# A change to a kernel

A Trainium2 kernel in raw Bass. Each change is traced through the code before it is run; then its result is given, and at the end why.

## The inputs

From the reference program:

~~~python
D_MODEL = 1024
BATCH = 1
SEQ = 512
DEPTH = 1
HEAD_DIM = 64
A_Q_HEADS = 6
A_KV_HEADS = 2
A_GROUPS = A_Q_HEADS // A_KV_HEADS
B_Q_HEADS = 6
B_KV_HEADS = 2
B_GROUPS = B_Q_HEADS // B_KV_HEADS
M_HEADS = 4
N_MEM = 256
GRID_W = 64
Q_BLOCK = 128
WINDOW = 128
ROPE_THETA = 10000.0
N_BRANCHES = 3
N_EXPERTS = 32
TOP_K = 4
D_EXPERT = D_MODEL
SWIGLU_ALPHA = 1.702
SWIGLU_LIMIT = 7.0
MOE_BLOCK = 128
EPS = 1e-6
A_Q = A_Q_HEADS * HEAD_DIM
A_KV = A_KV_HEADS * HEAD_DIM
B_Q = B_Q_HEADS * HEAD_DIM
B_KV = B_KV_HEADS * HEAD_DIM
M_Q = M_HEADS * HEAD_DIM
GATE_W = N_BRANCHES * D_MODEL
IN_WIDTH = A_Q + 2 * A_KV + B_Q + 2 * B_KV + M_Q + GATE_W
kernel_name = "hybrid_gated_gqa_window_memory_moe_encoder"
_drawn_inputs = setup_inputs
def setup_inputs(seed: int = 0) -> dict:
    key = jax.random.key(seed)
    ks = jax.random.split(key, 24)
    f32 = jnp.float32
    w = lambda k, shape, fan_in: jax.random.normal(k, shape, f32) * fan_in ** -0.5
    gain = lambda k, shape: 1.0 + 0.02 * jax.random.normal(k, shape, f32)
    small = lambda k, shape, sc: sc * jax.random.normal(k, shape, f32)
    L = DEPTH
    return {
        "x": jax.random.normal(ks[0], (BATCH, SEQ, D_MODEL), f32),
        "mem": jax.random.normal(ks[1], (BATCH, N_MEM, D_MODEL), f32),
        "norm_mix": gain(ks[2], (L, D_MODEL)),
        "w_in": w(ks[3], (L, D_MODEL, IN_WIDTH), D_MODEL),
        "q_norm_a": gain(ks[4], (L, HEAD_DIM)),
        "k_norm_a": gain(ks[5], (L, HEAD_DIM)),
        "sink_b": small(ks[6], (L, B_Q_HEADS), 0.5),
        "norm_mem": gain(ks[7], (L, D_MODEL)),
        "w_mem_kv": w(ks[8], (L, D_MODEL, 2 * M_Q), D_MODEL),
        "w_branch_a": w(ks[9], (L, A_Q, D_MODEL), A_Q),
        "w_branch_b": w(ks[10], (L, B_Q, D_MODEL), B_Q),
        "w_branch_m": w(ks[11], (L, M_Q, D_MODEL), M_Q),
        "w_out": w(ks[12], (L, D_MODEL, D_MODEL), D_MODEL),
        "norm_ffn": gain(ks[13], (L, D_MODEL)),
        "w_router": w(ks[14], (L, D_MODEL, N_EXPERTS), D_MODEL),
        "b_router": small(ks[15], (L, N_EXPERTS), 0.01),
        "w_gate_up": w(ks[16], (L, N_EXPERTS, D_MODEL, 2 * D_EXPERT), D_MODEL),
        "b_gate_up": small(ks[17], (L, N_EXPERTS, 2 * D_EXPERT), 0.02),
        "w_down": w(ks[18], (L, N_EXPERTS, D_EXPERT, D_MODEL), D_EXPERT),
        "b_down": small(ks[19], (L, N_EXPERTS, D_MODEL), 0.02),
        "norm_final": gain(ks[20], (D_MODEL,)),
    }
def setup_inputs(seed=0):
    import zlib
    import numpy as np
    out = dict(_drawn_inputs(seed))
    spreads = {}
    factors = {'norm_mix': 3.018,
     'q_norm_a': 6.422,
     'k_norm_a': 7.023,
     'sink_b': 61.576,
     'norm_mem': 5.471,
     'b_gate_up': 18.361,
     'b_down': 21.312,
     'norm_final': 8.678,
     'norm_ffn': 4.428,
     'b_router': 6.634}
    for name, (base, spread) in spreads.items():
        noise = np.random.default_rng([zlib.crc32(name.encode()), seed]).standard_normal(out[name].shape)
        drawn = base * np.exp(spread * noise) if base else spread * noise
        out[name] = __import__('jax').numpy.asarray(drawn.astype(out[name].dtype))
    for name, factor in factors.items():
        out[name] = (out[name] * factor).astype(out[name].dtype)
    return out
~~~

## The kernel

This version passes the check below. Parts that the changes do not touch are left out, as marked.

~~~python
from contextlib import ExitStack
import numpy as np
import concourse.bass as bass
from concourse import mybir
ALU = mybir.AluOpType
ACT = mybir.ActivationFunctionType
AX_X = mybir.AxisListType.X
F32 = mybir.dt.float32
F32R = mybir.dt.float32r
BF16 = mybir.dt.bfloat16
I32 = mybir.dt.int32
U32 = mybir.dt.uint32
P = 128
D = 1024
SEQ = 512
TB = SEQ // P
KD = D // P
N_MEM = 256
MB = N_MEM // P
HD = 64
N_Q = 6
GROUPS = 3
M_HEADS = 4
GRID_W = 64
EPS = 1e-6
SCALE = HD ** -0.5
MASKED = -1e30
N_EXP = 32
TOP_K = 4
ALPHA = 1.702
LIMIT = 7.0
SLOTS = 96
MAX_JOBS = (SEQ * TOP_K + N_EXP * (SLOTS - 1)) // SLOTS + 1
MOST_BLOCKS = -(-SEQ // SLOTS)
MIN_PAIRS = SEQ * TOP_K // SLOTS // 2
NJ = MAX_JOBS + MAX_JOBS % 2 + 1
CHOICES = TB * TOP_K
LIMIT_SIG = LIMIT * ALPHA
QA, KA, VA = 0, 384, 512
QB, KB, VB = 640, 1024, 1152
QM, GATES = 1280, 1536
COLS = 512
UNIT = KD * COLS
W_ROPE = 4 * TB * HD
def constants():
    pos = np.arange(SEQ, dtype=np.int32)
    def cos_sin(p, d):
        inv = np.float32(10000.0) ** (-np.arange(0, d, 2, dtype=np.float32) / np.float32(d))
        ang = p.astype(np.float32)[:, None] * inv[None, :].astype(np.float32)
        c, s = np.cos(ang), np.sin(ang)
        return np.concatenate([c, c], 1), np.concatenate([-s, s], 1)
# ... lines 52 to 58 left out
    for t in range(TB):
        cols[:, t] = t * P + p
    cols[:, 4] = SEQ + p + 1
    cols[:, 6] = p
    cols[:, 7] = 1.0
    before = (p[:, None] < p[None, :]).astype(np.float32)
    counter = np.broadcast_to(p[None, :].astype(np.float32), (P, P))
    mask_prev = np.where(p[None, :] >= p[:, None], 0.0, MASKED)
    mask_next = np.where(p[None, :] <= p[:, None], 0.0, MASKED)
    fixed = np.concatenate([np.eye(P), counter, cols, before, mask_prev, mask_next], 1)
    return np.ascontiguousarray(fixed.astype(np.float32)), np.ascontiguousarray(rope.astype(np.float32))
class Tally:
    def __init__(self, eng, sem, start=0):
        self.eng, self.sem, self.n = eng, sem, start
    def inc(self, ins):
        ins.then_inc(self.sem, 1)
        self.n += 1
    def link(self, ins):
        self.inc(ins)
        self.eng.wait_ge(self.sem, self.n)
def encoder_kernel(nc, x, mem, norm_mix, w_in, q_norm_a, k_norm_a, sink_b, norm_mem, w_mem_kv,
# ... lines 80 to 82 left out
    with ctx:
        KIB = 1024
        base = -(-nc.sbuf_base // 32) * 32
        ctx.enter_context(nc.sbuf_tensor("whole_sbuf", [P, (nc.sbuf_usable_end - base - 64) // 4], F32))
        def sb(name, shape, dt, at):
            return nc.alloc_sbuf_tensor_at(name, shape, dt, offset=base + at)
        def sem(name):
            return ctx.enter_context(nc.semaphore(name))
# ... lines 91 to 99 left out
        probs = sb("probs", [P, TB, COLS], F32, 120 * KIB)
        y_hi = sb("y_hi", [P, KD, SEQ], F32R, 96 * KIB)
        y_lo = sb("y_lo", [P, KD, SEQ], F32R, 112 * KIB)
        h_hi = sb("h_hi", [P, KD, SEQ], F32R, 128 * KIB)
        h_lo = sb("h_lo", [P, KD, SEQ], F32R, 144 * KIB)
        mem_hi = sb("mem_hi", [P, KD, N_MEM], F32R, 160 * KIB)
        mem_lo = sb("mem_lo", [P, KD, N_MEM], F32R, 168 * KIB)
        y_t = sb("y_t", [P, KD, SEQ], F32, 160 * KIB)
        kv_mem = sb("kv_mem", [P, MB, COLS], F32, 166 * KIB)
        merged = sb("merged", [P, TB, D], F32, 160 * KIB)
        h2 = sb("h2", [P, TB, D], F32, 160 * KIB)
        bias_f = sb("bias_f", [96, 3 * D], F32, 176 * KIB)
        q_t = sb("q_t", [P, N_Q, SEQ], F32, 176 * KIB)
        k_t = sb("k_t", [P, SEQ], F32, 188 * KIB)
        probs_t = sb("probs_t", [P, TB, SEQ], F32, 190 * KIB)
        rope_sb = sb("rope_sb", [P, 2, TB, HD], F32, 190 * KIB)
        rope_cos = sb("rope_cos", [P, 512], F32, 194 * KIB)
# ... lines 117 to 126 left out
        def small(name, shape, dt):
            nonlocal at
            t = sb(name, shape, dt, at)
            size = int(np.prod(shape[1:])) * (2 if dt == BF16 else 4)
            at += -(-size // 32) * 32
            return t
# ... lines 133 to 160 left out
        before = small("before", [P, P], F32)
# ... lines 162 to 192 left out
        A_AT = (96, 104, 64, 72, 80, 88, 32, 40, 48, 56, 144, 152)
# ... lines 194 to 197 left out
        xt_lo = sb("xt_lo", [P, KD, SLOTS], F32R, 163 * KIB)
        xg = [sb(f"xg{i}", [SLOTS, D], F32, (166 + 4 * i) * KIB) for i in range(2)]
        at_hi = sb("at_hi", [P, KD, SLOTS], F32R, 174 * KIB)
        at_lo = sb("at_lo", [P, KD, SLOTS], F32R, 177 * KIB)
        sg_sb = sb("sg_sb", [SLOTS, D], F32, 180 * KIB)
        act_sb = sb("act_sb", [SLOTS, D], F32, 184 * KIB)
        y_sb = sb("y_sb", [SLOTS, D], F32, 188 * KIB)
        at = 192 * KIB
        job_table = small("job_table", [1, 2, 64], I32)
# ... lines 207 to 213 left out
        no_rows = small("no_rows", [SLOTS, 1], I32)
        gather_row = small("gather_row", [SLOTS, 2], I32)
        sum_row = small("sum_row", [SLOTS, 2], I32)
        job_hot_b = small("job_hot_b", [96, NJ], BF16)
# ... lines 218 to 224 left out
        ps = ctx.enter_context(nc.psum_tensor("ps", [P, 8, 512], F32))
        h2_rows = nc.dram_tensor("h2_rows", (SEQ + SLOTS, D), F32).ap()
        x_rows = nc.dram_tensor("x_rows", (SEQ + SLOTS, D), F32).ap()
# ... lines 228 to 261 left out
        qk_low = sem("qk_low")
        qk_high = sem("qk_high")
        score_ps = sem("score_ps")
        max_ready = sem("max_ready")
        exp_done = sem("exp_done")
        sink_done = sem("sink_done")
        probs_ready = sem("probs_ready")
        pt_ps = sem("pt_ps")
        pt_done = sem("pt_done")
        y_ps = sem("y_ps")
        y_done = sem("y_done")
        y_hi_done = sem("y_hi_done")
        y_lo_done = sem("y_lo_done")
        gate_done = sem("gate_done")
        gated_done = sem("gated_done")
        merge_done = sem("merge_done")
        mt_ps = sem("mt_ps")
        m_hi_done = sem("m_hi_done")
        m_lo_done = sem("m_lo_done")
        x2_done = sem("x2_done")
        sq2_done = sem("sq2_done")
        ms2_ready = sem("ms2_ready")
        rt2_ready = sem("rt2_ready")
        h2_done = sem("h2_done")
        h2t_ps = sem("h2t_ps")
        h2t_a = sem("h2t_a")
        h2t_d = sem("h2t_d")
        lt_ps = sem("lt_ps")
        lt_sb = sem("lt_sb")
        lg_ps = sem("lg_ps")
        rows_out = sem("rows_out")
        top_ready = sem("top_ready")
        top_exp = sem("top_exp")
        chosen_ready = sem("chosen_ready")
        place_ps = sem("place_ps")
        blocks_ready = sem("blocks_ready")
        blocks_ps = sem("blocks_ps")
        hot_ready = sem("hot_ready")
        hot_ps = sem("hot_ps")
        vals_ready = sem("vals_ready")
        slots_ps = sem("slots_ps")
        hot_b_ready = sem("hot_b_ready")
        limits_ready = sem("limits_ready")
        table_ready = sem("table_ready")
        slots_ready = sem("slots_ready")
        xg_in = [sem(f"xg_in{i}") for i in range(2)]
        x_ps = sem("x_ps")
        xt_hi_done = sem("xt_hi_done")
        xt_lo_done = sem("xt_lo_done")
        expert_gu_ready = sem("expert_gu_ready")
        expert_dn_ready = sem("expert_dn_ready")
        under_limit = sem("under_limit")
        sg_ready = sem("sg_ready")
        l_ready = sem("l_ready")
        gs_ready = sem("gs_ready")
        act_ready = sem("act_ready")
        at_ps = sem("at_ps")
        at_hi_done = sem("at_hi_done")
        at_lo_done = sem("at_lo_done")
        y_ready = sem("y_ready")
        gate_kept = sem("gate_kept")
        added = sem("added")
        marked = sem("marked")
        rows_kept = sem("rows_kept")
        xf_in = [sem(f"xf_in{t}") for t in range(TB)]
        fgain_in = sem("fgain_in")
        fsq_done = sem("fsq_done")
        fms_ready = sem("fms_ready")
        frt_ready = sem("frt_ready")
        out_ready = sem("out_ready")
        out_done = sem("out_done")
        w_in_k = w_in[0].rearrange("(k p) n -> p k n", p=P)
        w_kv_k = w_mem_kv[0].rearrange("(k p) n -> p k n", p=P)
        w_out_k = w_out[0].rearrange("(k p) n -> p k n", p=P)
        def kview(t, k, n):
            return t[:, 0:k * n].rearrange("p (k n) -> p k n", k=k)
        def unit_parts(u):
            r = kview(raw[u % 2], KD, COLS)
            if u < 3:
                return [(r, w_in_k[:, :, u * COLS:(u + 1) * COLS])]
            if u == 3:
                return [(r, w_kv_k)]
            if u >= 16:
                return [(r, w_out_k[:, :, (u - 16) * COLS:(u - 15) * COLS])]
            half, branch = (u - 4) // 2 // 3, (u - 4) // 2 % 3
            if u % 2 == 0:
                c = GATES + branch * D + half * COLS
                return [(r, w_in_k[:, :, c:c + COLS])]
            n = slice(half * COLS, (half + 1) * COLS)
            if branch == 2:
                return [(r[:, 0:2, :], w_branch_m[0].rearrange("(k p) n -> p k n", p=P)[:, :, n])]
            w = (w_branch_a, w_branch_b)[branch][0].rearrange("(g j d) n -> g d j n", g=2, d=HD)
            return [(r[HD * g:HD * (g + 1), 0:GROUPS, :], w[g][:, :, n]) for g in range(2)]
        UNITS = 18
        BANK = [0 if u == 3 else 4 * (u % 2) for u in range(18)]
        UNIT_K = [KD] * 4 + [KD, 3, KD, 3, KD, 2] * 2 + [KD, KD]
        UNIT_TB = [TB, TB, TB, MB] + [TB] * 14
        GEMMS = [0]
# ... lines 360 to 365 left out
        def halves(u):
            mid = (UNIT_K[u] + 1) // 2
            return ((0, mid), (mid, UNIT_K[u]))
        def split_high(act, u):
            if u >= 2:
                act.wait_ge(gemm_ps, GEMMS[u - 1])
            for a, b in halves(u):
                act.wait_ge(*((first_in, 16) if u == a == 0 else (raw_in[u % 2], RAW_BASE[u])))
                nc.scalar.activation(wh[u % 2][:, a * COLS:b * COLS], raw[u % 2][:, a * COLS:b * COLS],
                                     ACT.Copy).then_inc(wh_done, 1)
        def split_low(dve, u, parts=(0, 1)):
            for n in parts:
                a, b = halves(u)[n]
                dve.wait_ge(wh_done, 2 * u + n + 1)
                nc.vector.tensor_tensor(wl[u % 2][:, a * COLS:b * COLS], raw[u % 2][:, a * COLS:b * COLS],
                                        wh[u % 2][:, a * COLS:b * COLS].bitcast(F32), ALU.subtract).then_inc(wl_done, 1)
        HEADS = [("a", GROUPS * g + j, g, j) for g in range(2) for j in range(GROUPS)]
        HEADS += [("m", m // 2 + GROUPS * (m % 2), m % 2, 6 + m // 2) for m in range(M_HEADS)]
        HEADS += [("b", GROUPS * g + j, g, GROUPS + j) for g in range(2) for j in range(GROUPS)]
        NH = len(HEADS)
        FIRST = {n: "amb".index(HEADS[n][0]) for n in range(NH) if n == 0 or HEADS[n][0] != HEADS[n - 1][0]}
        FIRST_B = M_HEADS + N_Q
        WIDTH = {"m": N_MEM, "a": SEQ, "b": 3 * P}
        PAIRS = (GROUPS, M_HEADS // 2, GROUPS)
        PREP_BANKS = [0, 4, 7, 11]
        PREP_LOW = [0, 4, 7, 11]
        PREP_HIGH = [0, 3, 5, 8]
        def window(qb):
            lo, hi = max(qb - 1, 0), min(qb + 2, TB)
            return lo, hi, lo - (qb - 1)
        wgu = w_gate_up[0].rearrange("e (k p) n -> e p k n", p=P)
        wdn = w_down[0].rearrange("e (k p) n -> e p k n", p=P)
        DN_PARTS = KD // 2
        PARTS, A_SLOTS, H_SLOTS = KD + DN_PARTS, 12, 8
        H_LEAD, LOW_LEAD = 8, 7
        W1, G1 = 2 * UNITS, GEMMS[UNITS]
        def value(i, per_pair, plus):
            return i * (2 * per_pair) + plus
        def stream(b, p):
            return KD + b * PARTS + p
        def wait_raw(eng, i, m):
            eng.wait_ge(part_in[m % A_SLOTS], i * 32 + 16 * (m // A_SLOTS + 1))
        def wait_high(eng, i, m):
            eng.wait_ge(wh_done, i * (2 * PARTS) + (W1 + m + 1))
        def wait_low(eng, i, m):
            eng.wait_ge(wl_done, i * (2 * PARTS) + (W1 + m + 1))
        def wait_part(eng, i, m):
            eng.wait_ge(gemm_ps, i * (2 * PARTS) + (G1 + m + 1))
        block = ctx.enter_context(nc.Block())
        @block.sync
        def _(sp):
# ... lines 417 to 419 left out
            def load_unit(u):
                if u >= 2:
                    sp.wait_ge(wl_done, 2 * (u - 1))
                for dst, src in unit_parts(u):
                    sp.dma_start(dst, src).then_inc(raw_in[u % 2], 16)
# ... lines 425 to 450 left out
            def load_gu(e, m, k):
                sp.dma_start(a_w[m % A_SLOTS][:], wgu[e, :, k, :]).then_inc(part_in[m % A_SLOTS], 16)
            def load_dn(e, m, q):
                sp.dma_start(a_w[m % A_SLOTS][:].rearrange("p (k n) -> p k n", k=2), wdn[e, :, 2 * q:2 * q + 2, :]).then_inc(part_in[m % A_SLOTS], 16)
            for k in (0, 1):
                load_gu(0, k, k)
            for n in range(2):
                sp.wait_ge(wl_done, 2 * (UNITS - 1 + n))
                for k in (2 + 2 * n, 3 + 2 * n):
                    load_gu(0, k, k)
            sp.dma_start(h2_rows[SEQ:SEQ + SLOTS, :], x[0, 0:SLOTS, :]).then_inc(rows_out, 16)
            sp.wait_ge(gemm_ps, GEMMS[UNITS - 1])
            for k in (6, 7):
# ... lines 464 to 473 left out
            with sp.Fori(0, pairs_but_one) as i:
                for b in range(2):
                    e_gu = sp.value_load(job_table[0:1, 0, bass.ds(i * 2 + b + 1, 1)], min_val=0, max_val=N_EXP - 1)
                    e_dn = sp.value_load(job_table[0:1, 0, bass.ds(i * 2 + b, 1)], min_val=0, max_val=N_EXP - 1)
                    for k in range(KD):
                        wait_part(sp, i, stream(b, k) - A_SLOTS)
                        load_gu(e_gu, stream(b, k), k)
                    for q in range(DN_PARTS):
                        wait_part(sp, i, stream(b, KD + q) - A_SLOTS)
                        load_dn(e_dn, stream(b, KD + q), q)
            e_last = [sp.value_load(job_table[0:1, 0, bass.ds(pairs_but_one * 2 + b, 1)], min_val=0, max_val=N_EXP - 1) for b in range(2)]
            for p in range(PARTS + DN_PARTS):
                m = stream(0, p)
# ... lines 487 to 492 left out
            sp.dma_start(final_gain[:], norm_final.rearrange("(a n) -> a n", a=1).to_broadcast([P, D])).then_inc(fgain_in, 16)
            sp.wait_ge(added, pairs_but_one * 32 + 48)
            for t in range(TB):
                sp.dma_start(xf[:, t, :], x_rows[t * P:(t + 1) * P, :]).then_inc(xf_in[t], 16)
# ... lines 497 to 501 left out
        def _(act):
# ... lines 503 to 521 left out
            def take_mem():
                for q in range(KD // 2):
                    act.wait_ge(tr_ps, KD + q + 1)
                    for k in (2 * q, 2 * q + 1):
                        ins = nc.scalar.activation(mem_hi[:, k, :], ps[:, 4 + q, (k % 2) * N_MEM:(k % 2 + 1) * N_MEM], ACT.Identity,
                                                   scale=gains[:, KD + k:KD + k + 1])
                    ins.then_inc(h_hi_done, 1)
            def take_proj(u, pieces, row=0):
                for t in range(UNIT_TB[u]):
                    if u == 0 and t == 2:
                        take_mem()
                    act.wait_ge(gemm_ps, GEMMS[u] + t + 1)
                    for dst, a, b in pieces(t):
                        src, n = ps[:, BANK[u] + t, a:b], b - a
                        if n == N_Q * HD:
                            dst = dst.rearrange("p (j g d) -> p g j d", g=2, d=HD)
                            src = src.rearrange("p (g j d) -> p g j d", g=2, d=HD)
                        ins = nc.scalar.activation(dst, src, ACT.Copy, scale=row_rstd[:, row + t:row + t + 1])
                    ins.then_inc(proj_done, 1)
# ... lines 541 to 548 left out
            def prepare(b):
                for j in range(PAIRS[b]):
                    act.wait_ge(qk_ps, PREP_BANKS[b] + j + 1)
                    nc.scalar.activation(q_t[0:HD, j, :], ps[0:HD, 4 + j, :], ACT.Copy).then_inc(qk_low, 1)
                act.wait_ge(qk_ps, PREP_BANKS[b + 1])
                nc.scalar.activation(k_t[:], ps[:, 4 + PAIRS[b], :], ACT.Copy).then_inc(qk_low, 1)
# ... lines 555 to 568 left out
            def take_probs_t(n):
                kind = HEADS[n][0]
                if n:
                    act.wait_ge(y_ps, n)
                for qb in range(TB):
                    act.wait_ge(pt_ps, TB * n + qb + 1)
                    lo, hi = window(qb)[:2] if kind == "b" else (0, WIDTH[kind] // P)
                    nc.scalar.activation(probs_t[:, lo:hi, qb * P:(qb + 1) * P],
                                         ps[:, 4 + qb % 2, 0:(hi - lo) * P].rearrange("p (c q) -> p c q", q=P),
                                         ACT.Copy).then_inc(pt_done, 1)
            def take_y(n):
                half, chunk = HEADS[n][2:]
                act.wait_ge(y_ps, n + 1)
                nc.scalar.activation(y_t[HD * half:HD * (half + 1), chunk, :], ps[HD * half:HD * (half + 1), 6 + n % 2, :],
                                     ACT.Copy).then_inc(y_done, 1)
# ... lines 584 to 604 left out
            def take_merged(ks):
                for k in ks:
                    act.wait_ge(mt_ps, k + 1)
                    nc.scalar.activation(h_hi[:, k, :], ps[:, k, :], ACT.Copy).then_inc(m_hi_done, 1)
# ... lines 609 to 620 left out
            def square(t):
                act.wait_ge(x2_done, TB + t + 1)
                if t:
                    act.wait_ge(sq2_done, t)
                nc.scalar.activation(ps[:, 2:4, :], x2[:, t, :].rearrange("p (a n) -> p a n", a=2), ACT.Square,
                                     accum_out=row_ss[:, t:t + 1]).then_inc(sq2_done, 1)
                act.wait_ge(ms2_ready, t + 1)
                nc.scalar.activation(row_rt[:, t:t + 1], row_ms[:, t:t + 1], ACT.Sqrt).then_inc(rt2_ready, 1)
            def take_h2(t):
                act.wait_ge(h2t_ps, t + 1)
                if t:
                    act.wait_ge(lt_ps, t)
                nc.scalar.activation(h2_t[:, 0:4, :], ps[:, 0, :].rearrange("p (k m) -> p k m", k=4),
                                     ACT.Copy).then_inc(h2t_a, 1)
            def moe_high(i, m):
                wait_raw(act, i, m)
                if m >= H_SLOTS or not isinstance(i, int):
                    wait_part(act, i, m - H_SLOTS)
                nc.scalar.activation(h_w[m % H_SLOTS][:], a_w[m % A_SLOTS][:], ACT.Copy).then_inc(wh_done, 1)
# ... lines 640 to 655 left out
            def of_two_banks(n):
                return ps[:, n:n + 2, 0:4 * SLOTS]
            def name_gu(j):
                nc.scalar.activation(expert_gu[:], job_hot_b[:, bass.ds(j, 1)].to_broadcast([96, SLOTS]), ACT.Copy).then_inc(expert_gu_ready, 1)
            def name_dn(j):
                nc.scalar.activation(expert_dn[:], job_hot_b[:, bass.ds(j, 1)].to_broadcast([96, SLOTS]), ACT.Copy).then_inc(expert_dn_ready, 1)
            def take_xt(j):
                act.wait_ge(x_ps, j + 1)
                nc.scalar.activation(xt_hi[:].rearrange("p (h k) m -> p h (k m)", h=2), of_two_banks(6), ACT.Copy).then_inc(xt_hi_done, 1)
            def take_act(j):
                act.wait_ge(at_ps, j + 1)
                nc.scalar.activation(at_hi[:].rearrange("p (h k) m -> p h (k m)", h=2), of_two_banks(6), ACT.Copy).then_inc(at_hi_done, 1)
            def sigmoid(j):
                nc.scalar.activation(sg_sb[:].rearrange("p (h n) -> p h n", h=2), ps[0:SLOTS, 0:2, :], ACT.Relu, bias=limits[0:SLOTS, 0:1],
                                     scale=-1.0).then_inc(under_limit, 1)
                act.wait_ge(under_limit, j + 1)
                nc.scalar.activation(sg_sb[:], sg_sb[:], ACT.Sigmoid, bias=limits[0:SLOTS, 1:2], scale=-ALPHA).then_inc(sg_ready, 1)
            def keep_gate(j, b):
                nc.scalar.activation(y_gate[:, b:b + 1], slot_gates[:, bass.ds(j, 1)], ACT.Copy).then_inc(gate_kept, 1)
            def take_y(j, b):
                act.wait_ge(gate_kept, j + 1)
                act.wait_ge(added, j * 16 + 16)
                nc.scalar.activation(y_sb[:].rearrange("p (h n) -> p h n", h=2), ps[0:SLOTS, 4:6, :], ACT.Copy,
                                     scale=y_gate[:, b:b + 1]).then_inc(y_ready, 1)
            for m in (4, 5):
# ... lines 681 to 728 left out
            name_dn(pairs_but_one * 2 + 1)
            take_act(pairs_but_one * 2 + 1)
            take_y(pairs_but_one * 2, 0)
            keep_gate(pairs_but_one * 2 + 1, 1)
            wait_part(act, pairs_but_one, stream(0, PARTS + DN_PARTS - 1))
            take_y(pairs_but_one * 2 + 1, 1)
            for t in range(TB):
                act.wait_ge(xf_in[t], 16)
                nc.scalar.activation(ps[:, 2 * t:2 * t + 2, :], xf[:, t, :].rearrange("p (a n) -> p a n", a=2), ACT.Square,
                                     accum_out=f_ss[:, t:t + 1]).then_inc(fsq_done, 1)
                act.wait_ge(fms_ready, t + 1)
                nc.scalar.activation(f_rt[:, t:t + 1], f_ms[:, t:t + 1], ACT.Sqrt).then_inc(frt_ready, 1)
        @block.gpsimd
        def _(pool):
            step = Tally(pool, pool_chain)
            pool.dma_start(band[:, 0:2, :], fixed[:, 3 * P + 8:5 * P + 8].rearrange("p (a n) -> p a n", a=2)).then_inc(band_in, 16)
            pool.dma_start(ident_b[:], fixed[:, 0:P]).then_inc(band_in, 16)
            nc.gpsimd.memset(ones[:], 1.0)
            nc.gpsimd.memset(band[:, 2, :], MASKED).then_inc(ones_ready, 1)
            for g in range(3):
                rows = slice(N_EXP * g, N_EXP * (g + 1))
                pool.dma_start(bias_f[rows, 0:2 * D], b_gate_up[0]).then_inc(bias_in, 16)
                pool.dma_start(bias_f[rows, 2 * D:3 * D], b_down[0]).then_inc(bias_in, 16)
            pool.wait_ge(bias_in, 96)
            def to_parts(rows):
                step.inc(nc.gpsimd.tensor_copy(bias_gu[rows, :], bias_f[rows, 0:2 * D]))
                step.link(nc.gpsimd.tensor_copy(bias_down[rows, :], bias_f[rows, 2 * D:3 * D]))
            def take_off(rows):
                step.inc(nc.gpsimd.tensor_tensor(bias_f[rows, 0:2 * D], bias_f[rows, 0:2 * D], bias_gu[rows, :], ALU.subtract))
                step.link(nc.gpsimd.tensor_tensor(bias_f[rows, 2 * D:3 * D], bias_f[rows, 2 * D:3 * D], bias_down[rows, :],
                                                  ALU.subtract))
            to_parts(slice(0, 96))
            for lo in (32, 64):
                take_off(slice(lo, lo + 32))
                to_parts(slice(lo, lo + 32))
            take_off(slice(64, 96))
            to_parts(slice(64, 96))
            nc.gpsimd.memset(q_t[:], 0.0).then_inc(q_zero, 1)
            def mark(n):
                pool.wait_ge(marked, n)
                nc.gpsimd.tensor_tensor(mark_sb[:], ones[0:1, 0:1], ones[0:1, 0:1], ALU.mult).then_inc(marked, 1)
            def keep_row(row, j):
                nc.gpsimd.tensor_tensor(row, slot_rows[:, bass.ds(j, 1)], no_rows[:], ALU.add).then_inc(rows_kept, 1)
            def gather(s):
                nc.gpsimd.indirect_dma_start(out=xg[s][:], out_offset=None, in_=h2_rows,
                                             in_offset=bass.IndirectOffsetOnAxis(ap=gather_row[:, s:s + 1], axis=0)).then_inc(xg_in[s], 16)
            def add_rows(s):
                nc.gpsimd.indirect_dma_start(out=x_rows, out_offset=bass.IndirectOffsetOnAxis(ap=sum_row[:, s:s + 1], axis=0),
                                             in_=y_sb[:], in_offset=None, compute_op=ALU.add).then_inc(added, 16)
            pool.dma_start(x_rows[SEQ:SEQ + SLOTS, :], x[0, 0:SLOTS, :]).then_inc(added, 16)
            pool.wait_ge(rows_out, 16 * (1 + 2 * TB))
            nc.gpsimd.memset(limits[:, 0:1], LIMIT)
            nc.gpsimd.memset(limits[:, 1:2], LIMIT_SIG).then_inc(limits_ready, 1)
            nc.gpsimd.memset(no_rows[:], 0).then_inc(marked, 1)
            nc.gpsimd.memset(mark_sb[:], 0.0).then_inc(marked, 1)
            pool.wait_ge(marked, 2)
            pool.wait_ge(slots_ready, 1)
            for j in range(2):
                keep_row(gather_row[:, j:j + 1], j)
                pool.wait_ge(rows_kept, j + 1)
                gather(j)
            pool.wait_ge(x_ps, 1)
            keep_row(gather_row[:, 0:1], 2)
            pool.wait_ge(rows_kept, 3)
            gather(0)
            pairs_but_one = pool.value_load(job_table[0:1, 1, 1:2], min_val=MIN_PAIRS - 1, max_val=NJ // 2 - 1)
            def scatter(j, b):
                pool.wait_ge(y_ready, j + 2)
                pool.wait_ge(added, j * 16 + 16)
                mark(j * 3 + 4)
                add_rows(b)
            with pool.Fori(0, pairs_but_one) as i:
                for b in range(2):
                    j = i * 2 + b
                    pool.wait_ge(x_ps, j + 2)
                    mark(j * 3 + 2)
                    keep_row(gather_row[:, 1 - b:2 - b], j + 3)
                    keep_row(sum_row[:, b:b + 1], j)
                    pool.wait_ge(rows_kept, j * 2 + 5)
                    mark(j * 3 + 3)
                    gather(1 - b)
                    scatter(j, b)
            for b in range(2):
                j = pairs_but_one * 2 + b
                mark(j * 3 + 2)
                keep_row(sum_row[:, b:b + 1], j)
                pool.wait_ge(rows_kept, pairs_but_one * 4 + 4 + b)
                mark(j * 3 + 3)
                scatter(j, b)
            pool.wait_ge(added, pairs_but_one * 32 + 48)
            pool.wait_ge(xg_in[0], pairs_but_one * 16 + 32)
        @block.vector
        def _(dve):
            step = Tally(dve, dve_chain)
            dve.wait_ge(tr_ps_gain, 1)
            nc.vector.tensor_copy(gains[:], ps[:, 0, 0:2 * KD]).then_inc(gains_ready, 1)
            dve.wait_ge(gains_ready, 1)
            for k in range(KD):
                dve.wait_ge(h_hi_done, k + 1)
                nc.vector.scalar_tensor_tensor(out=h_lo[:, k, :], in0=ps[:, k, :], scalar=gains[:, k:k + 1],
                                               in1=h_hi[:, k, :].bitcast(F32), op0=ALU.mult, op1=ALU.subtract).then_inc(h_lo_done, 1)
            split_low(dve, 0)
            split_low(dve, 1)
            dve.wait_ge(sq_done, TB + MB)
            nc.vector.tensor_scalar(row_ms[:, 0:6], row_ss[:, 0:6], 1.0 / D, EPS, ALU.mult, ALU.add).then_inc(ms_ready, 1)
            dve.wait_ge(rt_ready, 1)
            nc.vector.reciprocal(row_rstd[:, 0:6], row_rt[:, 0:6]).then_inc(rstd_ready, 1)
# ... lines 836 to 845 left out
            step.link(nc.vector.tensor_tensor(squares[:], proj[:, :, 0:COLS], proj[:, :, 0:COLS], ALU.mult))
            step.link(nc.vector.tensor_reduce(head_ss[:], squares[:].rearrange("p t (h d) -> p (t h) d", d=HD), AX_X, ALU.add))
            nc.vector.tensor_scalar(head_ss[:], head_ss[:], 1.0 / HD, EPS, ALU.mult, ALU.add).then_inc(ms_ready, 1)
            dve.wait_ge(rt_ready, 2)
            step.link(nc.vector.reciprocal(head_ss[:], head_rt[:]))
# ... lines 851 to 858 left out
            def rotate(t, c0, table, by_cos, by_sin, groups):
# ... lines 860 to 868 left out
                dve.wait_ge(dve_chain, step.n)
                total = nc.vector.tensor_tensor(v, by_cos[:], by_sin[:], ALU.add)
                if table is rope_b and t == TB - 1:
                    total.then_inc(rope_done, 1)
                else:
                    step.link(total)
            for t in range(TB):
                rotate(t, QA, rope_sb, rope_cos, rope_sin, 2)
            nc.vector.tensor_scalar(sinks8[:], sinks[:].rearrange("p (h a) -> p h a", a=1).to_broadcast([P, N_Q, TB]), 1.0 / SCALE, None,
                                    ALU.mult).then_inc(rope_done, 1)
            split_low(dve, 3)
            split_low(dve, 4)
            def prepare(b):
                for j in range(PAIRS[b]):
                    dve.wait_ge(qk_ps, PREP_BANKS[b] + j + 1)
                    nc.vector.tensor_copy(q_t[HD:P, GROUPS + j, :], ps[HD:P, 4 + j, :]).then_inc(qk_high, 1)
            def maxima(n, half):
                kind, h = HEADS[n][:2]
                qs = slice(2 * half, 2 * half + 2)
                dve.wait_ge(score_ps, TB * n + 2 * half + 2)
                m = head_max[:, n % 2, qs]
                step.link(nc.vector.tensor_reduce(m, ps[:, qs, 0:WIDTH[kind]], AX_X, ALU.max))
                if kind == "b":
                    step.link(nc.vector.tensor_tensor(m, m, sinks8[:, h, qs], ALU.max))
                nc.vector.tensor_scalar(neg_max[:, n % 2, qs], m, -SCALE, None, ALU.mult).then_inc(max_ready, 1)
            def normalise(n, half):
                kind = HEADS[n][0]
                qs = slice(2 * half, 2 * half + 2)
                total = row_sum[:, n % 2, qs]
                dve.wait_ge(exp_done, TB * n + 2 * half + 2)
                if kind == "b":
                    dve.wait_ge(sink_done, 2 * (n - FIRST_B) + half + 1)
                    step.link(nc.vector.tensor_tensor(total, total, sink_exp[:, n % 2, qs], ALU.add))
                step.link(nc.vector.reciprocal(row_inv[:, n % 2, qs], total))
                for qb in range(2 * half, 2 * half + 2):
                    p = probs[:, qb, 0:WIDTH[kind]]
                    nc.vector.tensor_scalar(p, p, row_inv[:, n % 2, qb:qb + 1], None, ALU.mult).then_inc(probs_ready, 1)
            dve.wait_ge(q_zero, 1)
            for n in range(NH):
# ... lines 908 to 925 left out
            def take_merged(ks):
                for k in ks:
                    dve.wait_ge(m_hi_done, k + 1)
                    nc.vector.tensor_tensor(h_lo[:, k, :], ps[:, k, :], h_hi[:, k, :].bitcast(F32), ALU.subtract).then_inc(m_lo_done, 1)
            for i in range(6):
# ... lines 931 to 936 left out
                for t in range(TB):
# ... lines 938 to 947 left out
                    dve.wait_ge(gated_done, TB * i + t + 1)
                    nc.vector.tensor_tensor(m, m, gated[:, t % 2, :], ALU.add).then_inc(merge_done, 1)
                if i == 5:
                    split_low(dve, 16, (1,))
                    take_merged(range(KD // 2, KD))
                split_low(dve, 7 + 2 * i)
            def moe_low(i, m):
                wait_high(dve, i, m)
                nc.vector.tensor_tensor(l_w[m % A_SLOTS][:], a_w[m % A_SLOTS][:], h_w[m % H_SLOTS][:].bitcast(F32),
                                        ALU.subtract).then_inc(wl_done, 1)
            def add_x(n, t):
                dve.wait_ge(gemm_ps, GEMMS[16 + n] + t + 1)
                v = x2[:, t, n * COLS:(n + 1) * COLS]
                nc.vector.tensor_tensor(v, v, ps[:, 4 * n + t, :], ALU.add).then_inc(x2_done, 1)
            def norm_h2(t):
                dve.wait_ge(sq2_done, t + 1)
                nc.vector.tensor_scalar(row_ms[:, t:t + 1], row_ss[:, t:t + 1], 1.0 / D, EPS, ALU.mult, ALU.add).then_inc(ms2_ready, 1)
                dve.wait_ge(rt2_ready, t + 1)
                step.link(nc.vector.reciprocal(row_rstd[:, t:t + 1], row_rt[:, t:t + 1]))
                nc.vector.scalar_tensor_tensor(out=h2[:, t, :], in0=x2[:, t, :], scalar=row_rstd[:, t:t + 1], in1=ffn_gain[:],
                                               op0=ALU.mult, op1=ALU.mult).then_inc(h2_done, 1)
            def take_h2(t):
                dve.wait_ge(h2t_ps, t + 1)
                if t:
                    dve.wait_ge(lt_ps, t)
                nc.vector.tensor_copy(h2_t[:, 4:8, :], ps[:, 1, :].rearrange("p (k m) -> p k m", k=4)).then_inc(h2t_d, 1)
            def add_router_bias(t):
                dve.wait_ge(lt_ps, t + 1)
                nc.vector.tensor_scalar(logits_t[:, t, :], ps[0:N_EXP, 4 + t, 0:P], router_b[:, 0:1], None, ALU.add).then_inc(lt_sb, 1)
            def take_top(t):
                dve.wait_ge(lg_ps, t + 1)
                step.link(nc.vector.tensor_copy(logits[:, t, :], ps[:, 4 + t, P:P + N_EXP]))
                step.link(nc.vector.max(top_v[:, t, :], logits[:, t, :]))
                step.inc(nc.vector.max_index(top_i[:, t, :], top_v[:, t, :], logits[:, t, :]))
                nc.vector.tensor_scalar(top_neg[:, t:t + 1], top_v[:, t, 0:1], -1.0, None, ALU.mult).then_inc(top_ready, 1)
            experts = counter[:, 0:N_EXP].rearrange("p (e k) -> p e k", k=1).to_broadcast([P, N_EXP, TOP_K])
            def choose(t):
                dve.wait_ge(dve_chain, step.n)
                step.link(nc.vector.tensor_copy(top_if[:, t, :], top_i[:, t, :]))
                step.link(nc.vector.tensor_tensor(one_hot[:, t, :, :], experts,
                                                  top_if[:, t:t + 1, 0:TOP_K].to_broadcast([P, N_EXP, TOP_K]), ALU.is_equal))
                step.link(nc.vector.tensor_reduce(chosen[:, t, :], one_hot[:, t, :, :], AX_X, ALU.add))
                ins = nc.vector.tensor_tensor(chosen_sum[:, t + 1, :], chosen_sum[:, t, :], chosen[:, t, :], ALU.add)
                if t == TB - 1:
                    ins.then_inc(chosen_ready, 1)
                else:
                    step.inc(ins)
# ... lines 995 to 1017 left out
            step.inc(nc.vector.tensor_scalar(dest_vals[:, :, 0].rearrange("p (t k) -> p t k", t=TB),
                                             cols[:, 0:TB].rearrange("p (t a) -> p t a", a=1).to_broadcast([P, TB, TOP_K]), 1.0, None, ALU.add))
            dve.wait_ge(top_exp, TB)
            step.link(nc.vector.reciprocal(top_inv[:], top_sum[:]))
# ... lines 1022 to 1024 left out
            for m in range(MOST_BLOCKS):
                step.inc(nc.vector.tensor_scalar(count_gt[:, m, :], ps[:, 0, P:P + N_EXP], float(SLOTS * m), None, ALU.is_gt))
            dve.wait_ge(dve_chain, step.n)
            step.link(nc.vector.tensor_reduce(blocks[:], count_gt[:].rearrange("p m e -> p e m"), AX_X, ALU.add))
            step.link(nc.vector.tensor_scalar(blocks[:, 0:1], blocks[:, 0:1], 1.0, None, ALU.max))
            for g in range(3):
                step.inc(nc.vector.tensor_tensor_scan(blocks_end[:, g, :], ones[:, 0:N_EXP], blocks[:], 0.0, ALU.mult, ALU.add))
            dve.wait_ge(dve_chain, step.n)
            for g in range(3):
                nc.vector.tensor_tensor(blocks_start[:, g, :], blocks_end[:, g, :], blocks[:], ALU.subtract).then_inc(blocks_ready, 1)
            step.inc(nc.vector.tensor_scalar(job_table[0:1, 1, 1:2], blocks_end[0:1, 0, N_EXP - 1:N_EXP], 0.5, -0.75, ALU.mult, ALU.add))
            dve.wait_ge(blocks_ready, 3)
            step.link(nc.vector.scalar_tensor_tensor(out=place[:], in0=blocks_start[:, 0:1, :].to_broadcast([P, TB, N_EXP]), scalar=float(SLOTS),
                                                     in1=ps[:, 0, 0:P].rearrange("p (t e) -> p t e", t=TB), op0=ALU.mult, op1=ALU.add))
            for t in range(TB):
                step.inc(nc.vector.tensor_tensor(place_hot[:, t, :, :], one_hot[:, t, :, :],
                                                 place[:, t, :].rearrange("p (e k) -> p e k", k=1).to_broadcast([P, N_EXP, TOP_K]), ALU.mult))
            dve.wait_ge(dve_chain, step.n)
            for t in range(TB):
                step.inc(nc.vector.tensor_reduce(dest[:, t * TOP_K:(t + 1) * TOP_K], place_hot[:, t, :, :].rearrange("p e k -> p k e"), AX_X, ALU.add))
            dve.wait_ge(dve_chain, step.n)
            step.link(nc.vector.tensor_scalar(dest_job[:], dest[:], 1.0 / SLOTS, 0.5 / SLOTS - 0.5, ALU.mult, ALU.add))
# ... lines 1047 to 1049 left out
            def spread(v, n):
                return v.rearrange("p (c a) -> p c a", a=1).to_broadcast([P, TOP_K, n])
            def numbers(n):
                return counter[:, 0:n].rearrange("p (a j) -> p a j", a=1).to_broadcast([P, TOP_K, n])
# ... lines 1054 to 1069 left out
            nc.vector.scalar_tensor_tensor(out=slot_rows[:], in0=row_miss[:], scalar=-1.0, in1=ps[0:SLOTS, 3, 0:NJ],
                                           op0=ALU.add, op1=ALU.add).then_inc(slots_ready, 1)
            dve.wait_ge(hot_ps, 1)
            step.link(nc.vector.tensor_copy(job_table[0:1, 0, 0:NJ], ps[0:1, 2, 0:NJ]))
            nc.vector.memset(table_end[:], 0.0).then_inc(table_ready, 1)
            def low_xt(j):
                dve.wait_ge(xt_hi_done, j + 1)
                nc.vector.tensor_tensor(xt_lo[:].rearrange("p (h k) m -> p h (k m)", h=2), ps[:, 6:8, 0:4 * SLOTS],
                                        xt_hi[:].bitcast(F32).rearrange("p (h k) m -> p h (k m)", h=2), ALU.subtract).then_inc(xt_lo_done, 1)
            def low_act(j):
                dve.wait_ge(at_hi_done, j + 1)
                nc.vector.tensor_tensor(at_lo[:].rearrange("p (h k) m -> p h (k m)", h=2), ps[:, 6:8, 0:4 * SLOTS],
                                        at_hi[:].bitcast(F32).rearrange("p (h k) m -> p h (k m)", h=2), ALU.subtract).then_inc(at_lo_done, 1)
            def clamp(j):
                nc.vector.tensor_scalar(act_sb[:].rearrange("p (h n) -> p h n", h=2), ps[0:SLOTS, 2:4, :], LIMIT, -LIMIT,
                                        ALU.min, ALU.max).then_inc(l_ready, 1)
            def activate(j):
                dve.wait_ge(sg_ready, j + 1)
                sg = sg_sb[:].rearrange("p (h n) -> p h n", h=2)
                nc.vector.scalar_tensor_tensor(out=sg, in0=ps[0:SLOTS, 0:2, :], scalar=LIMIT, in1=sg,
                                               op0=ALU.min, op1=ALU.mult).then_inc(gs_ready, 1)
                dve.wait_ge(l_ready, j + 1)
                dve.wait_ge(gs_ready, j + 1)
                nc.vector.scalar_tensor_tensor(out=act_sb[:], in0=act_sb[:], scalar=1.0, in1=sg_sb[:],
                                               op0=ALU.add, op1=ALU.mult).then_inc(act_ready, 1)
            for m in (1, 2):
                moe_low(0, m)
# ... lines 1097 to 1133 left out
            for t in range(TB):
                dve.wait_ge(fsq_done, t + 1)
                nc.vector.tensor_scalar(f_ms[:, t:t + 1], f_ss[:, t:t + 1], 1.0 / D, EPS, ALU.mult, ALU.add).then_inc(fms_ready, 1)
                dve.wait_ge(frt_ready, t + 1)
                step.link(nc.vector.reciprocal(f_rstd[:, t:t + 1], f_rt[:, t:t + 1]))
# ... lines 1139 to 1141 left out
        def _(pe):
            def three(bank, hi, lo, w_hi, w_lo, start, stop):
                nc.tensor.matmul(bank, hi, w_hi, start=start, stop=False)
                nc.tensor.matmul(bank, hi, w_lo, start=False, stop=False)
                return nc.tensor.matmul(bank, lo, w_hi, start=False, stop=stop)
            def gemm(u, hi, lo, free, ks=None, ready=None):
                n_k = UNIT_K[u]
                ks = ks or range(n_k)
# ... lines 1150 to 1162 left out
            def turn(bank, col, src):
                n = src.shape[0]
                return nc.tensor.transpose(ps[0:src.shape[1], bank, col:col + n], src, ident[0:n, 0:n])
# ... lines 1166 to 1227 left out
            def turn_probs(n, qb):
                kind = HEADS[n][0]
                pe.wait_ge(probs_ready, TB * n + qb + 1)
                if qb >= 2 or n:
                    pe.wait_ge(pt_done, TB * n + qb - 1)
                lo, hi, off = window(qb) if kind == "b" else (0, WIDTH[kind] // P, 0)
                for c in range(hi - lo):
                    last = turn(4 + qb % 2, c * P, probs[:, qb, (off + c) * P:(off + c + 1) * P])
                last.then_inc(pt_ps, 1)
# ... lines 1237 to 1266 left out
            def turn_merged(ks, free):
                if ks[0]:
                    pe.wait_ge(merge_done, 4 * TB)
                for k in ks:
                    free(k)
                    for t in range(TB):
                        last = turn(k, t * P, merged[:, t, k * P:(k + 1) * P])
                    last.then_inc(mt_ps, 1)
            for i in range(6):
                def gate_bank(t):
                    if i == 0:
                        pe.wait_ge(exp_done, TB * NH)
                    else:
                        pe.wait_ge(gate_done, TB * (i - 1) + t + 1)
                def branch_bank(t):
                    if i == 0:
                        pe.wait_ge(y_lo_done, 1)
                    else:
                        pe.wait_ge(gated_done, TB * (i - 1) + t + 1)
# ... lines 1286 to 1293 left out
            turn_merged(range(mid, KD), lambda k: None)
            gemm(16, h_hi, h_lo, lambda t: None, range(mid, KD), lambda k: pe.wait_ge(m_lo_done, k + 1))
            def turn_h2(t):
                pe.wait_ge(h2_done, t + 1)
                if t:
                    pe.wait_ge(h2t_a, t)
                    pe.wait_ge(h2t_d, t)
                for k in range(KD):
                    last = turn(k // 4, (k % 4) * P, h2[:, t, k * P:(k + 1) * P])
                last.then_inc(h2t_ps, 1)
            def route(t):
                pe.wait_ge(router_in, 64)
                pe.wait_ge(h2t_a, t + 1)
                pe.wait_ge(h2t_d, t + 1)
                for k in range(KD):
                    last = nc.tensor.matmul(ps[0:N_EXP, 4 + t, 0:P], router_w[:, k, :], h2_t[:, k, :], start=k == 0, stop=k == KD - 1)
                last.then_inc(lt_ps, 1)
            def turn_logits(t):
                pe.wait_ge(lt_sb, t + 1)
                turn(4 + t, P, logits_t[:, t, :]).then_inc(lg_ps, 1)
            def router_between(t):
                if t == 2:
                    turn_h2(0)
                if t == 3:
                    route(0)
                    turn_h2(1)
# ... lines 1320 to 1341 left out
            def turn_tokens(s):
                for k in range(KD):
                    last = turn(6 + k // 4, (k % 4) * SLOTS, xg[s][:, k * P:(k + 1) * P])
                last.then_inc(x_ps, 1)
            def turn_act(j):
                pe.wait_ge(act_ready, j + 1)
                for k in range(KD):
                    last = turn(6 + k // 4, (k % 4) * SLOTS, act_sb[:, k * P:(k + 1) * P])
                last.then_inc(at_ps, 1)
# ... lines 1351 to 1390 left out
            pe.wait_ge(table_ready, 1)
            pe.wait_ge(xg_in[0], 16)
            turn_tokens(0)
            gate_up(0, 0, 0, lambda k: None)
            pe.wait_ge(xg_in[1], 16)
            turn_tokens(1)
            pairs_but_one = pe.value_load(job_table[0:1, 1, 1:2], min_val=MIN_PAIRS - 1, max_val=NJ // 2 - 1)
            with pe.Fori(0, pairs_but_one) as i:
                for b in range(2):
                    j = i * 2 + b
                    def last_act(k):
                        if k == 1:
                            turn_act(j)
                    def next_tokens(q):
                        if q == 0:
                            pe.wait_ge(xg_in[b], i * 16 + 32)
                            turn_tokens(b)
                    pe.wait_ge(gs_ready, j + 1)
# ... lines 1409 to 1412 left out
            def last_act_but_one(k):
                if k == 1:
                    turn_act(j)
            def last_act_of_all(q):
                if q == 2:
                    turn_act(j + 1)
# ... lines 1419 to 1423 left out
_INS = ["x", "mem", "norm_mix", "w_in", "q_norm_a", "k_norm_a", "sink_b", "norm_mem", "w_mem_kv", "w_branch_a", "w_branch_b",
        "w_branch_m", "w_out", "norm_ffn", "w_router", "b_router", "w_gate_up", "b_gate_up", "w_down", "b_down", "norm_final"]
def kernel(**inputs):
# ... lines 1427 to 1431 left out
    for name, a in [(n, inputs[n]) for n in _INS] + [("fixed", fixed), ("rope", rope)]:
        a = np.ascontiguousarray(a)
        arrays[f"in_{name}"] = a
        args.append(nc.dram_tensor(f"in_{name}", a.shape, mybir.dt.from_np(a.dtype), kind="ExternalInput").ap())
    out = nc.dram_tensor("out_x", (1, SEQ, D), F32, kind="ExternalOutput").ap()
# ... lines 1437 to 1440 left out
~~~

## The check

Each version is built for the chip and then run in the instruction-level simulator with its race detector on. The run must end, and the outputs must be finite and agree with the reference within bounds. A version can fail by a data race, a semaphore race, a deadlock, NaN or inf, wrong values, a read of memory that it has not written, or a refusal by the build. The simulator fills memory that was never written with NaN and refuses most reads of bytes that still belong to an earlier tile.

## Change 1, to the kernel above

~~~diff
--- before.py
+++ after.py
@@ -304,6 +304,7 @@
         limits_ready = sem("limits_ready")
         table_ready = sem("table_ready")
         slots_ready = sem("slots_ready")
+        xg_clear = sem("xg_clear")
         xg_in = [sem(f"xg_in{i}") for i in range(2)]
         x_ps = sem("x_ps")
         xt_hi_done = sem("xt_hi_done")
@@ -771,16 +772,21 @@
                 nc.gpsimd.tensor_tensor(row, slot_rows[:, bass.ds(j, 1)], no_rows[:], ALU.add).then_inc(rows_kept, 1)
             def gather(s):
                 nc.gpsimd.indirect_dma_start(out=xg[s][:], out_offset=None, in_=h2_rows,
-                                             in_offset=bass.IndirectOffsetOnAxis(ap=gather_row[:, s:s + 1], axis=0)).then_inc(xg_in[s], 16)
+                                             in_offset=bass.IndirectOffsetOnAxis(ap=gather_row[:, s:s + 1], axis=0),
+                                             bounds_check=SEQ - 1, oob_is_err=False).then_inc(xg_in[s], 16)
             def add_rows(s):
                 nc.gpsimd.indirect_dma_start(out=x_rows, out_offset=bass.IndirectOffsetOnAxis(ap=sum_row[:, s:s + 1], axis=0),
-                                             in_=y_sb[:], in_offset=None, compute_op=ALU.add).then_inc(added, 16)
+                                             in_=y_sb[:], in_offset=None, bounds_check=SEQ - 1, oob_is_err=False,
+                                             compute_op=ALU.add).then_inc(added, 16)
             pool.dma_start(x_rows[SEQ:SEQ + SLOTS, :], x[0, 0:SLOTS, :]).then_inc(added, 16)
             pool.wait_ge(rows_out, 16 * (1 + 2 * TB))
             nc.gpsimd.memset(limits[:, 0:1], LIMIT)
             nc.gpsimd.memset(limits[:, 1:2], LIMIT_SIG).then_inc(limits_ready, 1)
             nc.gpsimd.memset(no_rows[:], 0).then_inc(marked, 1)
             nc.gpsimd.memset(mark_sb[:], 0.0).then_inc(marked, 1)
+            for s in range(2):
+                nc.gpsimd.memset(xg[s][:], 0.0).then_inc(xg_clear, 1)
+            pool.wait_ge(xg_clear, 2)
             pool.wait_ge(marked, 2)
             pool.wait_ge(slots_ready, 1)
             for j in range(2):
~~~

### Trace

1. The hunks, in order.
   - Semaphore `xg_clear` is added.
   - `gather(s)` gets `bounds_check=SEQ - 1, oob_is_err=False`. It touches `xg[s]`, `h2_rows`, `gather_row` and `xg_in[s]`.
   - `add_rows(s)` gets the same pair. It touches `x_rows`, `sum_row`, `y_sb` and `added`.
   - Two Pool memsets of `xg[0]` and `xg[1]` are added, each incrementing `xg_clear`, followed by `wait_ge(xg_clear, 2)`. They sit before `pool.wait_ge(slots_ready, 1)`.

2. `xg_clear`: both increments come from Pool memsets and only Pool waits, for the final total 2. No smaller value is awaited, so no other increment can meet that wait. The name is defined before the block. The memsets are fp32 on SBUF, which the GPSIMD engine may write.

3. Gather bound: a real slot holds a row 0..511 and is copied. An empty slot comes from `row_miss` and `cols[:, 4] = SEQ + p + 1`, less 1 by `scalar=-1.0, in1=..., op1=ALU.add`. That gives 512+p, for p up to 95 at most 607, against a bound of 511, so it is skipped. Does a skipped partition hold NaN? For jobs 0 and 1 it holds the memset zero. For job 2, gathered into `xg[0]`, it holds job 0's row or zero, both finite. A transpose, as a pass of data against identity, keeps these columns separate, and each slot remains its own row through gate_up and down. Values stay finite.

4. Scatter bound: `sum_row` is copied from the same `slot_rows`, so the skipped slots are exactly the empty ones. Formerly they went to rows 512 and up of `x_rows`. The final loads read only `x_rows[t * P:(t + 1) * P, :]`, t = 0..3, rows 0..511. Nothing is lost. The counts are unchanged: `added` is 16 after the pad DMA, 32 after job 0, and each `scatter` waits `j * 16 + 16`. The completion increment still belongs to each DMA.

5. Memset bytes: `xg[i]` is at (166 + 4i) KiB with 4 KiB per partition, so 166..170 and 170..174 KiB on partitions 0..95. Which other names cover them? `h2` is [P, 4, 1024] fp32 at 160 KiB: t=1 is 164..168, t=2 is 168..172, t=3 is 172..176. So `xg[0]` covers halves of h2 blocks 1 and 2, and `xg[1]` covers the second half of block 2 and the first half of block 3. `xt_lo` ends at 166 and `at_hi` starts at 174, so neither is hit.

6. Who still reads `h2`? First the row DMAs, which increment `rows_out`. `pool.wait_ge(rows_out, 16 * (1 + 2 * TB))` waits for 144, the pad DMA plus eight row DMAs, so those reads are over. Second, PE: `last = turn(k // 4, (k % 4) * P, h2[:, t, k * P:(k + 1) * P])` in `turn_h2(t)`. For t=3, k=0..3 reads 172..174 KiB, and t=2 reads all of 168..172.

7. Does anything order those PE reads before the memset? `turn_h2(3)` waits `h2_done` 4, `h2t_a` 3 and `h2t_d` 3, and signals `h2t_ps`. Pool waits for none of `h2t_ps`, `h2t_a`, `h2t_d`, `lt_ps` before the memset. Its preceding waits are `bias_in`, `step`'s own chain, and `rows_out`. The row DMAs need `h2` written, which `h2_done` gives, and that is the same event that starts the PE reads. The DMA and the transposes are two sibling readers. The SP lines around the row DMAs are left out; the printed SP waits there are on `wl_done` and `GEMMS[UNITS - 1]`, and a unit gemm count precedes `h2_done` for t=3, so it cannot cover the transposes.

8. Would the old code have had this? The first writer of `xg` was the gather, after `slots_ready`. That increment follows the route, `take_top`, `choose` and the place chain on DVE, which need `lg_ps` 4, hence `turn_logits(3)`, `route(3)` with `h2t_a` and `h2t_d` at 4, hence `turn_h2(3)` complete. `slots_ready` was the edge that closed it. The new memsets stand one wait too early, and `pool.wait_ge(marked, 2)` only counts Pool's own work.

9. Memset before gather on the same bytes: `pool.wait_ge(xg_clear, 2)` stands before the gather. This write-after-write is closed. The neighbouring memsets of `no_rows` and `mark_sb` are disjoint from `xg`, at 192 KiB and above or elsewhere in the small area.

10. Weighing: the bounded gather and scatter, their counts and the stale rows hold up. The memsets of `xg[0]` and `xg[1]` write bytes of `h2` that PE transposes read, with no semaphore path between them. If the memset lands first, zeros enter the router logits, but the missing order exists on every schedule. The forecast is a race report between the Pool memset and the PE reads of `h2`. The remaining doubt lies in the unseen SP lines.

Verdict before the run: it fails with a data race (chance of passing: 10 in 100).

### Result

The version failed with a data race.

~~~text
RaceCondition: Single-core race (core 0)
WRITE(xg0_182) without proper synchronization with prior op READ(h2_75) which is PE instruction #1943, but this WRITE is only synchronized with PE instructions through #1933.
Prior Instruction I-5589 :  PE Matmult wait:S[h2t_d]>=2 out=[dt.float32@ps_set:[[4096, 128], [1, 128]]] in=[dt.float32@ident_109_set:[[128, 128], [1, 128]], dt.float32@h2_75_set+2048:[[4096, 128], [1, 128]]] start_tensor_calc=True stop_tensor_calc=True is_transpose=True tile_size=(128, 128) tile_position=(0, 0) 
Current Instruction I-1853 :  PL Memset out=[dt.float32@xg0_182_set:[[1024, 96], [1, 1024]]] mode=Const constant=0  update:S[xg_clear]++1
~~~

## Trying a fix

Step 7 found it: the Pool memset I-1853 of `xg0_182` has no path from the PE transpose #1943 of `h2_75`, Pool being ordered only through PE #1933. The memsets need the order that `slots_ready` gave the gathers, so both belong behind that wait.

~~~diff
--- before.py
+++ after.py
@@ -785,9 +785,9 @@
             nc.gpsimd.memset(no_rows[:], 0).then_inc(marked, 1)
             nc.gpsimd.memset(mark_sb[:], 0.0).then_inc(marked, 1)
+            pool.wait_ge(marked, 2)
+            pool.wait_ge(slots_ready, 1)
             for s in range(2):
                 nc.gpsimd.memset(xg[s][:], 0.0).then_inc(xg_clear, 1)
             pool.wait_ge(xg_clear, 2)
-            pool.wait_ge(marked, 2)
-            pool.wait_ge(slots_ready, 1)
             for j in range(2):
                 keep_row(gather_row[:, j:j + 1], j)
~~~

The memsets now start after `slots_ready`, where the first gather into the same bytes was already safe, so the router's reads of `h2` are over for both buffers. `xg_clear` still reaches 2 before any gather, and PE reads `xg` only after `xg_in`. No count or byte total changes. The remaining risk is a second fault in the bounded gathers or scatters, such as how skipped rows are handled; it looks small. Chance of passing: 90 in 100.

The patched version passed the check.

The run confirms that the moved memsets race with no reader of `h2`; it was in the simulator, not on a chip. The patch cures the fault by an order that exists in the program. It orders more than needed: the last transposes of `h2` would suffice, while the clears now follow the whole routing chain. They also stand between `slots_ready` and the first gather. The bounds, the clears and every count are kept.

## Why change 1 failed

The rule comes from the code and the message: a write into aliased bytes must follow every earlier reader, and the completion of one reader does not by itself cover a sibling reader. Before the change, `pool.wait_ge(slots_ready, 1)` protected these bytes, since the gather behind it was the first writer of `xg`.

A chip could be harmed too: the Trainium skill's architecture page says engines run in parallel unless a semaphore separates them. Zeros landing early would corrupt the router input (not run).

The trace in hindsight. The forecast was right. Steps 5 to 8 decided it, and they hold: the overlap in KiB, the PE reader, the DMA wait that proves the DMA reads finished but not PE transpose #1943, and the wait that used to close the gap. Recounted: 144, the row 607, the `added` totals 16 and 32, and the blocks under each `xg`. Steps 3 and 6 rested partly on left-out lines, for `row_miss` and for the row DMAs on SP; step 9 left the place of `mark_sb` open. The first result settles the doubt about the unseen SP waits. The patched version keeps the bounded gather and scatter and passes, so together with the cleared buffers they hold in the simulator.

To carry over. When an initialising write is added to a buffer that shares bytes with an older one, list every reader and writer of the older buffer and find, for each, an order before the new write, by a wait or an explicit drain, or through a chain of waits; a wait for the DMA that reads it does not by itself cover PE reads of the same bytes.
